# A change to a kernel

A Trainium2 kernel in raw Bass. Each change is traced through the code before it is run; then its result is given, and at the end why.

## The inputs

From the reference program:

~~~python
D_MODEL = 1024
BATCH = 1
SEQ = 512
DEPTH = 2
GRID_W = 64
CTX_LEN = 256
D_SSM = 512
D_FNET = 512
SSM_GROUP = 16
N_SSM_GROUPS = D_SSM // SSM_GROUP
STATE = 64
N_FNET_HEADS = 4
FNET_HEAD = D_FNET // N_FNET_HEADS
D_FF = 2816
N_MOD = 9
EPS = 1e-6
DT_MIN = 1e-3
DT_MAX = 1e-1
POS_BASE = 10000.0
kernel_name = "hybrid_s5_fnet_macaron_adaln_block"
_drawn_inputs = setup_inputs
def setup_inputs(seed: int = 0) -> dict:
    key = jax.random.key(seed)
    ks = jax.random.split(key, 24)
    f32 = jnp.float32
    D = D_MODEL
    G, P, H = N_SSM_GROUPS, STATE, SSM_GROUP
    nrm = lambda k, shape, s: jax.random.normal(k, shape, f32) * s
    n_idx = jnp.arange(P, dtype=f32)
    return {
        "x": nrm(ks[0], (BATCH, SEQ, D), 1.0),
        "c": nrm(ks[1], (BATCH, D), 1.0),
        "ctx": nrm(ks[2], (BATCH, CTX_LEN, D), 1.0),
        "c_ctx": nrm(ks[3], (D,), 1.0),
        "w_ada": nrm(ks[4], (DEPTH, D, N_MOD * D), 0.5 * D ** -0.5),
        "b_ada": nrm(ks[5], (DEPTH, N_MOD * D), 0.01),
        "norm_g": 1.0 + nrm(ks[6], (DEPTH, 6, D), 0.02),
        "ffn1_gu": nrm(ks[7], (DEPTH, D, 2 * D_FF), D ** -0.5),
        "ffn1_down": nrm(ks[8], (DEPTH, D_FF, D), D_FF ** -0.5),
        "ffn2_gu": nrm(ks[9], (DEPTH, D, 2 * D_FF), D ** -0.5),
        "ffn2_down": nrm(ks[10], (DEPTH, D_FF, D), D_FF ** -0.5),
        "w_in": nrm(ks[11], (DEPTH, D, D_SSM + D_FNET), D ** -0.5),
        "w_out": nrm(ks[12], (DEPTH, D_SSM + D_FNET, D), (D_SSM + D_FNET) ** -0.5),
        "ssm_lam_re": -0.5 + nrm(ks[13], (DEPTH, 2, G, P), 0.01),
        "ssm_lam_im": math.pi * n_idx + nrm(ks[14], (DEPTH, 2, G, P), 0.01),
        "ssm_log_dt": jax.random.uniform(ks[15], (DEPTH, 2, G), f32, math.log(DT_MIN), math.log(DT_MAX)),
        "ssm_b_re": nrm(ks[16], (DEPTH, 2, G, P, H), (2 * H) ** -0.5),
        "ssm_b_im": nrm(ks[17], (DEPTH, 2, G, P, H), (2 * H) ** -0.5),
        "ssm_c_re": nrm(ks[18], (DEPTH, 2, G, H, P), 2 ** -0.5),
        "ssm_c_im": nrm(ks[19], (DEPTH, 2, G, H, P), 2 ** -0.5),
        "ssm_d": nrm(ks[20], (DEPTH, D_SSM), 1.0),
        "w_glu": nrm(ks[21], (DEPTH, D_SSM, D_SSM), D_SSM ** -0.5),
        "w_fmix": nrm(ks[22], (DEPTH, N_FNET_HEADS, FNET_HEAD, FNET_HEAD), FNET_HEAD ** -0.5),
    }
def setup_inputs(seed=0):
    import zlib
    import numpy as np
    out = dict(_drawn_inputs(seed))
    spreads = {}
    factors = {'b_ada': 3.746, 'norm_g': 4.388, 'ssm_lam_re': 8.0}
    for name, (base, spread) in spreads.items():
        noise = np.random.default_rng([zlib.crc32(name.encode()), seed]).standard_normal(out[name].shape)
        drawn = base * np.exp(spread * noise) if base else spread * noise
        out[name] = __import__('jax').numpy.asarray(drawn.astype(out[name].dtype))
    for name, factor in factors.items():
        out[name] = (out[name] * factor).astype(out[name].dtype)
    return out
~~~

## The kernel

This version passes the check below. Parts that the changes do not touch are left out, as marked.

~~~python
import math
from contextlib import ExitStack
import numpy as np
import concourse.bass as bass
from concourse import mybir
DEPTH, D, SEQ, CTX = 2, 1024, 512, 256
TOK = SEQ + CTX
FF = 2816
KC = D // 128
FC = FF // 128
NMOD = 9
EPS = 1e-6
GRID_W = 64
# ... lines 14 to 16 left out
NST = 64
T8 = 8
NCH = TOK // T8
CCH = CTX // T8
NPAIR = 16
LD = 2 * NPAIR
QP = NPAIR // HC
# ... lines 24 to 27 left out
RAW_SLOTS, SPLIT_SLOTS = 3, 3
PIECES = 2 * HC
RIDE = 3
TWO_PI = 2 * math.pi
MAGIC = 12582912.0
PI_A, PI_B = 6.28125, 0.0019350051879882812
PI_C = TWO_PI - PI_A - PI_B
# ... lines 35 to 40 left out
def build(nc, x, c, ctx_in, c_ctx, w_ada, b_ada, norm_g, ffn1_gu, ffn1_down, ffn2_gu, ffn2_down, w_in, w_out,
# ... lines 42 to 46 left out
    def sb(name, shape, kb, dt=f32):
        return nc.alloc_sbuf_tensor_at(name, shape, dt, offset=BASE + int(kb * K))
    def sem(name):
        return stack.enter_context(nc.semaphore(name))
    def scratch(name, shape):
        return nc.dram_tensor(name, shape, f32, kind="Internal").ap()
    xT = sb("xT", [128, KC, TOK], 0)
# ... lines 54 to 69 left out
    siluC = keep("siluC", [128, KC, 2])
    skipD = keep("skipD", [128, 2, DEPTH, HC])
    coefA = keep("coefA", [128, KC, 2])
    coefS = keep("coefS", [128, KC, 2])
# ... lines 74 to 79 left out
    P8I = keep("P8I", [128, 2 * LD])
# ... lines 81 to 90 left out
    adaW = sb("adaW", [128, 2, KC, RIDE * 128], 170)
    sq = sb("sq", [128, KC, TOK], 170)
    sgate = sb("sgate", [128, 2, TOK], 194)
# ... lines 94 to 111 stand in the diff
    gt = sb("gt", [128, 2, QP, 128], 8)
    CTr = sb("CTr", [128, LD, GH], 12)
    CTi = sb("CTi", [128, LD, GH], 14)
    BbR = sb("BbR", [128, LD, GH], 16)
# ... lines 116 to 147 left out
    ps = stack.enter_context(nc.psum_tensor("ps", [128, 8, 512], f32))
# ... lines 149 to 159 left out
    dve_chain, pool_chain = sem("dve_chain"), sem("pool_chain")
    counts = {"dve": 0, "pool": 0}
    def dlink(dve, ins):
        counts["dve"] += 1
        ins.then_inc(dve_chain, 1)
    def dsync(dve):
        dve.wait_ge(dve_chain, counts["dve"])
    def plink(pool, ins):
# ... lines 168 to 174 stand in the diff
    ada_sums, fold_made = sem("ada_sums"), sem("fold_made")
    ada_rows = sem("ada_rows")
    ada_turned = sem("ada_turned")
    ada_taken = sem("ada_taken")
# ... lines 179 to 219 left out
    rows = sem("rows")
# ... lines 221 to 280 left out
        F = Section("ffn", FFN_COUNTS)
        F.tag, F.layer, F.tok0, F.ride0, F.base = tag, layer, tok0, ride0, unit
        unit += 6 * (FC // 2)
        F.late = [unit + 1, unit + 2]
        F.gen = Section("gen", GEN_COUNTS) if gen else None
        F.spill = make_spill() if gen else None
        F.late_rides = 0 if ride0 is None else 1
        F.slots = 3 if gen else 4
        F.gu = gu[layer].rearrange("(k p) n -> p k n", p=128)
        F.down = down[layer].rearrange("(f p) n -> p f n", p=128)
        return F
    def make_norm(layer, k, tok0, weight, S=None):
        N = Section("post", {})
        N.spill = S.spill if S else None
        N.layer, N.k, N.tok0, N.weight = layer, k, tok0, weight
        return N
    def make_pre(layer, k, tok0):
        N = Section("pre", {})
        N.layer, N.k, N.tok0, N.sq = layer, k, tok0, sq
        N.banks = (4, 5) if k == 1 else (6, 7)
# ... lines 301 to 304 left out
        M.tag, M.layer, M.base = tag, layer, unit
# ... lines 306 to 327 left out
    pres = [pre_first] + [p[3] for p in plan[:-1]]
    for p, pre, N in zip(plan, pres, [None] + [p[2] for p in plan]):
# ... lines 330 to 332 left out
        pre.after = N
    NU = unit
# ... lines 335 to 342 stand in the diff
        return [(CTX, SEQ)] if tok0 else [(0, TOK // 2), (TOK // 2, TOK // 2)]
    def ps_pair(slot, tok0):
# ... lines 345 to 354 left out
    def split_hi(act, n):
        if n >= NU:
            return
        act.wait_ge(raw_ready[n % RAW_SLOTS], 16 * (n // RAW_SLOTS + 1))
        if n >= SPLIT_SLOTS:
            act.wait_ge(w_used, n - SPLIT_SLOTS + 1)
        nc.scalar.activation(wH[:, n % SPLIT_SLOTS, :], raw[:, n % RAW_SLOTS, :], ACT.Copy).then_inc(w_hi, 1)
    def split_lo(dve, n):
        if n >= NU:
            return
        dve.wait_ge(w_hi, n + 1)
        nc.vector.tensor_tensor(wL[:, n % SPLIT_SLOTS, :], raw[:, n % RAW_SLOTS, :],
                                wH[:, n % SPLIT_SLOTS, :].bitcast(f32), ALU.subtract).then_inc(w_lo, 1)
# ... lines 368 to 374 left out
    def project(tok0, slot, wpairs, xh, xl, shift=0):
        for i, (t0, w) in enumerate(halves(tok0)):
            t0 -= shift
            ins = three([(a, b, xh[:, k, t0:t0 + w], xl[:, k, t0:t0 + w]) for k, (a, b) in enumerate(wpairs)],
                        ps[:, 2 * slot + i, 0:w], True, True)
        return ins
# ... lines 381 to 387 stand in the diff
        order += [(k, u) for u in range(count) for k in range(lead, KC)]
        for k, u in order:
            if u == 0:
                pe.wait_ge(h_lo, KC * pre.nth + k + 1)
            wh, wl = wtile(base + u)
            for i, (t0, w) in enumerate(halves(pre.tok0)):
                ins = three([(wh[:, k, :], wl[:, k, :], hH[:, k, t0:t0 + w], hL[:, k, t0:t0 + w])],
# ... lines 395 to 400 stand in the diff
            load_unit(sp, F.base + i + 1, F.gu[:, :, FF + f * 128:FF + (f + 1) * 128])
        gate_up(0, 0)
        gate_up(1, 2)
# ... lines 404 to 412 left out
        if F.gen:
            sp.wait_ge(e_store, F.gen.n0["e_store"] + 16 * PIECES)
            sp.dma_start(fmixW[:], w_fmix[F.layer].rearrange("n p d -> p n d")).then_inc(fmix_in, 16)
# ... lines 416 to 422 stand in the diff
    AHEAD = 4
    def ride_at(F, s, j):
        q = 2 * s + j - F.late_rides
        return F.ride0 + q if F.ride0 is not None and q >= 0 else None
    def last_ride(F, s):
        return F.ride0 + FFN_RIDES - 1 if F.ride0 is not None and F.late_rides and s == NPH - 2 else None
# ... lines 429 to 435 stand in the diff
        done = ada_step[R % 2]
        before = STEPS * ((R - FIRST_RIDES) // 2)
        w = adaW[:, R % 2]
        stt, ts_ = nc.vector.scalar_tensor_tensor, nc.vector.tensor_scalar
        for i in range(first, last):
# ... lines 441 to 444 left out
            if i == 0 and R > FIRST_RIDES:
                dve.wait_ge(ada_step[(R - 1) % 2], STEPS * ((R - 1 - FIRST_RIDES) // 2) + 4)
            if i == 0:
                dve.wait_ge(ada_ready[R % 2], 16 * ((R - FIRST_RIDES) // 2 + 1))
# ... lines 449 to 463 left out
    def make_fold(dve, R):
        at = fold(R)
        for a in range(1, 4):
            ins = nc.vector.tensor_tensor(at, ident[:, 0:32] if a == 1 else at, ident[:, 32 * a:32 * a + 32], ALU.add)
            if a < 3:
                dlink(dve, ins)
                dsync(dve)
        ins.then_inc(fold_made, 1)
    def ada_block_sums(dve, R):
        n = R - FIRST_RIDES
        dve.wait_ge(ada_step[R % 2], STEPS * (n // 2 + 1))
        if n >= 2:
# ... lines 476 to 486 stand in the diff
        ins.then_inc(ada_used, 1)
    def ada_turn(pe, R, bank, col):
        pe.wait_ge(ada_rows, R + 1)
        nc.tensor.transpose(ps[:, bank, col:col + 128], modrow[:], ident[:]).then_inc(ada_turned, 1)
    def take_rows(act, R, bank, col):
        act.wait_ge(ada_used, R + 1)
        if R >= 1:
            act.wait_ge(ada_turned, R)
        else:
            act.wait_ge(s_id, 5)
        for j in range(RIDE):
            ins = nc.scalar.activation(modrow[32 * j:32 * j + 2, :], ps[32 * j:32 * j + 2, bank, col:col + 128], ACT.Copy)
        ins.then_inc(ada_rows, 1)
    def take_turned(act, R, bank, col):
        act.wait_ge(ada_turned, R + 1)
        nc.scalar.activation(modraw[:, R * RIDE:(R + 1) * RIDE, :],
                             ps[:, bank, col:col + 32 * RIDE].rearrange("p (a b) -> p a b", b=32)[:, :, 0:2], ACT.Copy)\
            .then_inc(ada_taken, 1)
    def ada_columns(pe, R, bank, col):
        pe.wait_ge(ada_sums, R - FIRST_RIDES + 1)
        pe.wait_ge(fold_made, 1 + R // (FIRST_RIDES + FFN_RIDES))
# ... lines 508 to 511 left out
        ins.then_inc(ada_used, 1)
    def take_columns(act, R, bank, col):
        act.wait_ge(ada_used, R + 1)
# ... lines 515 to 518 left out
        ins.then_inc(ada_taken, 1)
    def take_columns_late(dve, R, bank, col):
        dve.wait_ge(ada_used, R + 1)
# ... lines 522 to 524 left out
        ins.then_inc(ada_taken, 1)
# ... lines 526 to 541 left out
    def ffn_tensor(pe, F, pre):
        def gate_up(i, g, ride):
            if g >= F.slots:
                wait_tile(pe, F, g - F.slots)
            if ride is not None:
                ada_columns(pe, ride, 2 * tile_slot(F, g), TOK // 2)
            n = F.base + i
            pe.wait_ge(w_lo, n + 1)
            wh, wl = wtile(n)
            project(F.tok0, tile_slot(F, g), [(wh[:, k, :], wl[:, k, :]) for k in range(KC)], hH, hL).then_inc(w_used, 1)
        def down(i, g, p, between=None):
# ... lines 553 to 571 left out
        def last_down():
# ... lines 573 to 592 left out
            for h, (t0, w) in enumerate(halves(F.tok0)):
                for m in (KC - 2, KC - 1):
# ... lines 595 to 599 left out
                    if h < len(halves(F.tok0)) - 1:
                        ins.then_inc(half_ps, 1)
# ... lines 602 to 608 stand in the diff
                ride = ride_at(F, s, i // 2) if i % 2 == 0 else None
                gate_up(4 + 6 * s + i, 4 + 12 * s + i, ride)
            piece = s - 1 if F.gen and 1 <= s <= PIECES else None
            down(8 + 6 * s, 8 + 12 * s, s, None if piece is None else lambda: gen_turn(pe, F.gen, piece))
# ... lines 613 to 617 left out
    def head_weights(pe, S):
        pe.wait_ge(fmix_in, S.n0["fmix_in"] + 32)
        pe.wait_ge(strip_taken, S.n0["strip_taken"] + PIECES)
        for n in range(HC):
            for a in range(2):
                col = (n % 2) * 256 + a * 128
                ins = nc.tensor.matmul(ps[:, 6 + n // 2, col:col + 128], headDft[:, a, :], fmixW[:, n, :], start=True,
                                       stop=True)
        ins.then_inc(cw_ps, 1)
    def ffn_scalar(act, F, N):
# ... lines 628 to 634 stand in the diff
        def gate(i, g, f, ride):
            act.wait_ge(w_used, F.base + i + 1)
            if ride is not None:
# ... lines 638 to 643 left out
            split_hi(act, F.base + i + 3)
        def up(i, f):
# ... lines 646 to 651 stand in the diff
        for s in range(NPH - 1):
            for j in range(2):
# ... lines 654 to 667 left out
        if N.tok0 == 0:
            square_last(act, N, F)
# ... lines 670 to 675 stand in the diff
            dve.wait_ge(w_used, F.base + i + 1)
            dve.wait_ge(gate_read, F.n0["gate_read"] + f + 1)
# ... lines 678 to 684 left out
            nc.vector.tensor_tensor(midL[:, f % 4, F.tok0:TOK], midF[:, f % 2, F.tok0:TOK],
                                    midH[:, f % 4, F.tok0:TOK].bitcast(f32), ALU.subtract).then_inc(mid_lo, 1)
        def down(i, g, p, ride=None, last=None, following=None):
            for m in range(KC):
# ... lines 689 to 707 left out
                nc.vector.tensor_tensor(sb_pair(yT[:, m, :], F.tok0), ps_pair(tile_slot(F, g + m), F.tok0),
                                        sb_pair(yT[:, m, :], F.tok0), ALU.add).then_inc(down_read, 1)
# ... lines 710 to 744 left out
    def add_first_half(dve, S, m, slot):
        dve.wait_ge(half_ps, 2 * S.post.nth + m - (KC - 2) + 1)
        at = yT[:, m, 0:HALF]
        nc.vector.tensor_tensor(at, ps[:, 2 * slot, 0:HALF], at, ALU.add).then_inc(half_read, 1)
    def add_second_half(dve, m, slot, done):
        at = yT[:, m, HALF:TOK]
        nc.vector.tensor_tensor(at, ps[:, 2 * slot + 1, 0:HALF], at, ALU.add).then_inc(done, 1)
# ... lines 752 to 754 left out
    def gen_sync(sp, l, F):
        sp.wait_ge(x_spill, 16 * F.spill)
        sp.wait_ge(h_lo, KC * F.pre.nth + KC)
        for i, (bt, ct) in enumerate(((b_re, c_re), (b_im, c_im))):
            sp.dma_start(brow[:, i], bt[l].rearrange("d (q g) p h -> (g p) (d q) h", g=2)).then_inc(rows, 16)
            sp.dma_start(crow[:, i], ct[l].rearrange("d (q g) h p -> (g h) (d q) p", g=8)).then_inc(rows, 16)
    def gen_columns(pe, S):
        pe.wait_ge(rows, S.n0["rows"] + 16 * 4)
# ... lines 763 to 769 left out
    def gen_take_columns(act, S):
        act.wait_ge(ct_ps, S.n0["ct_ps"] + 1)
        nc.scalar.activation(CTr[:].rearrange("p t h -> p (t h)"), ps[:, 6, :], ACT.Copy)
        nc.scalar.activation(CTi[:].rearrange("p t h -> p (t h)"), ps[:, 7, :], ACT.Copy, scale=-1.0).then_inc(ct, 1)
# ... lines 774 to 783 left out
    def gen_take_turned(act, l, S, i):
        act.wait_ge(vt_ps, S.n0["vt_ps"] + i + 1)
        nc.scalar.activation(gVT[:].rearrange("p a t c -> p a (t c)"), ps[:, 6:8, :], ACT.Copy).then_inc(vt, 1)
# ... lines 787 to 816 left out
    def gen_take_lags(act, S, i):
# ... lines 818 to 822 left out
        nc.scalar.activation(strip[:, :, cols], ps[:, 6:8, cols], ACT.Copy).then_inc(strip_taken, 1)
    def spill_x(pool, S, pre):
        if pre.after:
# ... lines 826 to 834 stand in the diff
    def reload_x(pool):
        pool.dma_start(xT[:].rearrange("p k t -> p (k t)"), x_d).then_inc(x_back, 16)
    def gen_pool(pool, F):
        l, S = F.layer, F.gen
        tt = nc.gpsimd.tensor_tensor
        spill_x(pool, F, F.pre)
        plink(pool, nc.gpsimd.memset(Bw[:], 0.0))
        def level(i):
            if i == 0:
                return P8R[:, l * LD:(l + 1) * LD], P8I[:, l * LD:(l + 1) * LD]
# ... lines 845 to 850 stand in the diff
            plink(pool, tt(t1, brow[:, a], fr, ALU.mult))
# ... lines 852 to 895 left out
        def skip_lag(q):
# ... lines 897 to 901 left out
            plink(pool, tt(at, at, dterm[:], ALU.add))
            for p in range(QP):
                pool.dma_start(strip_d[l, q].rearrange("h (g w) -> h g w", g=QG)[:, 2 * p:2 * p + 2, :],
# ... lines 905 to 910 stand in the diff
            plink(pool, nc.gpsimd.memset(EG[:, 1, :, 0:1], 0.0))
# ... lines 912 to 994 left out
    def spread_matmuls(pe, bank_ctx, bank_lat, tok0, columns):
        for b in range(tok0 // 128, TOK // 128):
            bank, col = (bank_ctx, b * 128) if b < 2 else (bank_lat, b * 128 - CTX)
# ... lines 998 to 1039 left out
    def pre_spread(pe, N):
        pe.wait_ge(rs_x, N.nth + 1)
        spread_matmuls(pe, *N.banks, N.tok0, rstdX).then_inc(bc_x, 1)
# ... lines 1043 to 1060 left out
    def square_x(act, N, wait_chunk):
        for m in range(KC):
            wait_chunk(m)
            nc.scalar.activation(N.sq[:, m, N.tok0:TOK], xT[:, m, N.tok0:TOK], ACT.Square).then_inc(sq_x, 1)
    def add_shift(act, N, first=0, last=KC):
        for m in range(first, last):
            if m or N.tok0:
                act.wait_ge(h_tmp, KC * N.nth + m + 1)
            for t0, t1, v in token_segments(N.tok0):
                if m == 0 and N.tok0 == 0:
                    if v == CTXV:
                        act.wait_ge(h_tmp_ctx, N.nth + 1)
                    else:
                        act.wait_ge(h_tmp, KC * N.nth + 1)
                ins = nc.scalar.activation(hH[:, m, t0:t1], tmpN[:, m % 2, t0:t1], ACT.Identity,
                                           bias=coefS[:, m, v:v + 1])
                if m == 0 and N.tok0 == 0 and v == CTXV:
                    ins.then_inc(h_hi_ctx, 1)
            ins.then_inc(h_hi, 1)
# ... lines 1080 to 1082 left out
    def g_chunk(layer, i):
        at = (layer * 6 + i) * KC
        return gT[:, at:at + KC].unsqueeze(2).broadcast_to([128, KC, 2])
    def coef_post(dve, N):
        a, b = mod_chunk(N.layer, 3 * N.k + 2)
        dlink(dve, nc.vector.tensor_tensor(coefP[:], a, b, ALU.add))
# ... lines 1089 to 1101 stand in the diff
        b = N.tok0 // 128
        dve.wait_ge(sd_y, N.nth + 1)
# ... lines 1104 to 1121 left out
        columns(dve, N.banks[0], N.tok0, rstdX).then_inc(cols_x, 1)
    def inverse_x(dve, N):
# ... lines 1124 to 1129 stand in the diff
        def scaled(m, t0, t1, v):
            return nc.vector.scalar_tensor_tensor(tmpN[:, m % 2, t0:t1], xT[:, m, t0:t1], coefA[:, m, v:v + 1],
                                                  seg_ps(*N.banks, v), ALU.mult, ALU.mult)
        def low(m, t0, t1, v):
            return nc.vector.scalar_tensor_tensor(hL[:, m, t0:t1], tmpN[:, m % 2, t0:t1], coefS[:, m, v:v + 1],
                                                  hH[:, m, t0:t1].bitcast(f32), ALU.add, ALU.subtract)
        def rest(m):
            dve.wait_ge(h_hi, KC * N.nth + m + 1)
            for t0, t1, v in token_segments(N.tok0):
                ins = low(m, t0, t1, v)
            ins.then_inc(h_lo, 1)
        first = 0
        if N.tok0 == 0:
            c, l = token_segments(0)
            scaled(0, *c).then_inc(h_tmp_ctx, 1)
            scaled(0, *l).then_inc(h_tmp, 1)
            dve.wait_ge(h_hi_ctx, N.nth + 1)
            low(0, *c)
            scaled(1, *c)
            dve.wait_ge(h_hi, KC * N.nth + 1)
            low(0, *l).then_inc(h_lo, 1)
# ... lines 1151 to 1156 stand in the diff
                ins = scaled(m, t0, t1, v)
            ins.then_inc(h_tmp, 1)
            if m >= 1:
                rest(m - 1)
        rest(KC - 1)
# ... lines 1162 to 1168 left out
    def mix_sync(sp, M, pre):
# ... lines 1170 to 1209 left out
        sp.wait_ge(h_lo, KC * pre.nth + KC)
# ... lines 1211 to 1246 left out
        tt = nc.gpsimd.tensor_tensor
# ... lines 1248 to 1269 left out
    def half_k(pe, M, i, n, cols, k0, waits=None, parts=(0, 1)):
        wh, wl = wtile(M.base + n, 256)
        for h, (t0, w) in enumerate(halves(M.tok0)):
# ... lines 1273 to 1280 left out
    def mix_tensor(pe, M, pre):
# ... lines 1282 to 1289 left out
        def state_inputs(q):
# ... lines 1291 to 1296 left out
            for a in range(2):
                for t in range(QT):
                    for g2 in range(2):
                        rows = slice(g2 * NST, (g2 + 1) * NST)
                        bank, col = 4 + 2 * a + t // QP, (t % QP) * NCH
# ... lines 1302 to 1333 left out
        def outputs(q):
# ... lines 1335 to 1347 left out
            for p in range(QP):
                cols = slice(p * NCH + c0, (p + 1) * NCH)
                for d in range(2):
                    t = d * QP + p
                    for a, part in ((0, SR[q]), (1, SI[q])):
                        for g2 in range(2):
                            rows = slice(g2 * NST, (g2 + 1) * NST)
# ... lines 1355 to 1448 left out
    def out_done(eng, M, m, units, even, count):
        if m % 2:
            eng.wait_ge(w_used, M.base + units + m // 2 + 1)
        else:
            eng.wait_ge(even, count)
    INPUT_SEGS = ((0, 0, NCH, slice(0, NCH)), (1, 0, CCH, slice(CCH - 1, None, -1)),
                  (1, CCH, NCH, slice(NCH - 1, CCH - 1, -1)))
    def mix_scalar(act, M, N):
# ... lines 1457 to 1459 left out
        nc.scalar.activation(CW[:].rearrange("p n a d -> p (n a d)"), ps[:, 6:8, :].rearrange("p b c -> p (b c)"),
                             ACT.Copy).then_inc(cw, 1)
# ... lines 1462 to 1494 left out
        def take_channels(n):
# ... lines 1496 to 1500 left out
            nc.scalar.activation(PQ[:, n % 2, 6 - nb:6].rearrange("p b a d -> p (b a d)"),
                                 ps[:, 1:1 + nb // 2, :].rearrange("p b c -> p (b c)"), ACT.Copy).then_inc(pq, 1)
# ... lines 1503 to 1535 left out
        def round_g(q):
            act.wait_ge(y_back[q], M.n0["y_back"] + 16 * QG)
            nc.scalar.activation(hH[:, q, tok0:TOK], G[:, q, 0:T], ACT.Copy).then_inc(g_hi, 1)
        def take_fourier(m):
# ... lines 1540 to 1544 left out
            nc.scalar.activation(sb_pair(yT[:, m, :], tok0), ps_pair(out_tile(i), tok0), ACT.Copy).then_inc(of_read, 1)
# ... lines 1546 to 1589 left out
    def mix_vector(dve, M, pre):
        l, tok0, c0 = M.layer, M.tok0, M.c0
        T = TOK - tok0
        tt = nc.vector.tensor_tensor
# ... lines 1594 to 1601 left out
        def turn(q):
            dve.wait_ge(b_read, M.n0["b_read"] + q + 1)
            dve.wait_ge(set_e[q % 2], M.n0["set_e"] + 16 * (q // 2 + 1))
            if q:
                dve.wait_ge(states, M.n0["states"] + q)
            zr, zi = ZI[q % 2][:, 0], ZI[q % 2][:, 1]
            er, ei = Es[q % 2][:, 0], Es[q % 2][:, 1]
            dlink(dve, tt(za[:], zr, er, ALU.mult))
            dlink(dve, tt(zc[:], zi, er, ALU.mult))
            dsync(dve)
            dlink(dve, tt(zi, zi, ei, ALU.mult))
            dlink(dve, tt(zr, zr, ei, ALU.mult))
            dsync(dve)
            dlink(dve, tt(za[:], za[:], zi, ALU.add))
            tt(zc[:], zc[:], zr, ALU.subtract).then_inc(turned, 1)
        def scan(q):
# ... lines 1618 to 1621 left out
            for t in range(QT):
                col = L0 + (t // QP) * NPAIR + q * QP + t % QP
# ... lines 1624 to 1660 left out
        def rest_g(m):
            dve.wait_ge(g_hi, M.n0["g_hi"] + m + 1)
            tt(hL[:, m, tok0:TOK], G[:, m, 0:T], hH[:, m, tok0:TOK].bitcast(f32), ALU.subtract).then_inc(g_lo, 1)
# ... lines 1664 to 1666 left out
        def cat_rest(m):
            dve.wait_ge(cat_hi, M.n0["cat_hi"] + m + 1)
            tt(by_chunk(hL, m, tok0), zt[:, m, 0:T].rearrange("p (t c) -> p t c", t=T8),
               by_chunk(hH, m, tok0).bitcast(f32), ALU.subtract).then_inc(cat_lo, 1)
        def add_half(m):
# ... lines 1672 to 1678 left out
            tt(at, ps_pair(out_tile(12 + m), tok0), at, ALU.add).then_inc(o_read, 1)
# ... lines 1680 to 1695 left out
        for m in range(KC):
# ... lines 1697 to 1707 left out
            add_half(m)
# ... lines 1709 to 1733 stand in the diff
        nc.gpsimd.memset(modrow[:], 0.0).then_inc(s_id, 1)
        pool.wait_ge(s_id, 3)
        nc.gpsimd.affine_select(out=ident[:], in_=ident[:], compare_op=ALU.not_equal, fill=1.0, base=0,
                                pattern=[[-1, 128]], channel_multiplier=1).then_inc(s_id, 1)
        nc.gpsimd.memset(ones[:, 1:2], EPS).then_inc(s_id, 1)
        pool.wait_ge(s_id, 5)
        plink(pool, nc.gpsimd.tensor_tensor(mask[:], ident[:, 0:GH], ident[:, 32:32 + GH], ALU.add))
# ... lines 1741 to 1751 stand in the diff
        pe.wait_ge(s_dt, 1)
        nc.tensor.transpose(ps[:, 6, 0:128], prow[:, 0, :], ident[:])
        nc.tensor.transpose(ps[:, 6, 128:256], prow[:, 5, :], ident[:])
        nc.tensor.transpose(ps[:, 6, 256:352], prow[0:96, 1, :], ident[0:96, 0:96])
        nc.tensor.transpose(ps[:, 6, 384:416], prow[0:32, 4, :], ident[0:32, 0:32])
# ... lines 1757 to 1789 stand in the diff
        nc.scalar.activation(lamT[:].rearrange("p a c -> p (a c)"), ps[:, 6, 0:256], ACT.Copy).then_inc(s_lam, 1)
        nc.scalar.activation(gT[:], ps[:, 6, 256:352], ACT.Copy).then_inc(s_parT, 1)
# ... lines 1792 to 1842 stand in the diff
            rows = SEQ // GRID_W
            if m < 4:
# ... lines 1845 to 1852 stand in the diff
        d(tt(t0, sh, sh, ALU.mult))
        d(ts_(cs, t0, -2.0, 1.0, ALU.mult, ALU.add))
        dlink(dve, nc.vector.memset(LkR[:, 0, :], 1.0))
# ... lines 1856 to 1858 left out
        def product(o_r, o_i, ar, ai, br, bi):
# ... lines 1860 to 1863 left out
            dlink(dve, tt(o_r, t0, t1, ALU.subtract))
            d(tt(o_i, t2, t3, ALU.add))
# ... lines 1866 to 1875 stand in the diff
        d(tt(t1, li, li, ALU.mult))
        d(tt(t0, t0, t1, ALU.add))
        d(nc.vector.reciprocal(lt[:, 11, :], t0))
# ... lines 1879 to 1885 left out
        product(lt[:, 13, :], lt[:, 14, :], lt[:, 15, :], lt[:, 16, :], lt[:, 15, :], lt[:, 16, :])
        dlink(dve, tt(t0, lt[:, 13, :], lt[:, 13, :], ALU.mult))
        d(tt(t1, lt[:, 14, :], lt[:, 14, :], ALU.mult))
# ... lines 1889 to 1902 stand in the diff
        for b in range(4):
            if b >= 2:
                pe.wait_ge(s_ocp, b - 1)
            for m in range(KC):
                bank = 4 + 2 * (b % 2) + m // 4
                ins = nc.tensor.transpose(ps[:, bank, (m % 4) * 128:(m % 4) * 128 + 128],
                                          xT[:, m, CTX + b * 128:CTX + (b + 1) * 128], ident[:])
            ins.then_inc(s_ops, 1)
    def end_scalar(act, N):
        for b in range(4):
            act.wait_ge(s_ops, b + 1)
            bank = 4 + 2 * (b % 2)
            nc.scalar.activation(ostage[:, b, :], ps[:, bank:bank + 2, :].rearrange("p b c -> p (b c)"), ACT.Copy)\
                .then_inc(s_ocp, 1)
    def end_sync(sp):
        for b in range(4):
            sp.wait_ge(s_ocp, b + 1)
            sp.dma_start(out[0, b * 128:(b + 1) * 128, :], ostage[:, b, :]).then_inc(s_out, 16)
        sp.wait_ge(s_out, 64)
    with stack:
# ... lines 1923 to 1947 left out
            end_tensor(pe, plan[-1][2])
# ... lines 1949 to 1955 stand in the diff
                if nxt:
# ... lines 1957 to 1978 left out
def shape_tables():
# ... lines 1980 to 1982 left out
    def code(n):
        ang = (np.arange(n, dtype=np.float32)[:, None] * omega[None, :]).astype(np.float32)
# ... lines 1985 to 1989 left out
    def rows(m):
# ... lines 1991 to 2013 left out
~~~

## The check

Each version is built for the chip and then run in the instruction-level simulator with its race detector on. The run must end, and the outputs must be finite and agree with the reference within bounds. A version can fail by a data race, a semaphore race, a deadlock, NaN or inf, wrong values, a read of memory that it has not written, or a refusal by the build. The simulator fills memory that was never written with NaN and refuses most reads of bytes that still belong to an earlier tile.

## Change 1, to the kernel above

~~~diff
--- before.py
+++ after.py
@@ -94,18 +94,18 @@
     midF = sb("midF", [128, 2, TOK], 200)
     tmpN = sb("tmpN", [128, 2, TOK], 200)
     adaP = sb("adaP", [128, RIDE * 128], 206)
-    modrow = sb("modrow", [128, 128], 206)
+    modrow = sb("modrow", [128, 128], 84)
     sumY = sb("sumY", [128, TOK], 194)
     xin = sb("xin", [128, 6, D], 146)
-    sq_first = sb("sq_first", [128, KC, TOK], 146)
-    ada_early = [adaW[:, 0], adaW[:, 1]] + [sb(f"ada_early{i}", [128, KC, RIDE * 128], 24 + 12 * i)[:] for i in range(4)]
-    ada_early += ada_early[0:2]
+    sq_first = sb("sq_first", [128, KC, TOK], 24)
+    ada_early = [adaW[:, 0], adaW[:, 1]] + [sb(f"ada_early{i}", [128, KC, RIDE * 128], kb)[:]
+                                            for i, kb in enumerate((48, 60, 134, 122, 146, 158))]
     prow = sb("prow", [128, 6, 128], 122)
     pdt = sb("pdt", [128, 4], 125)
     posR = sb("posR", [128, 4, SEQ // GRID_W], 125.25)
     posC = sb("posC", [128, 4, GRID_W], 125.5)
-    lamT = sb("lamT", [128, 2, 128], 127)
-    lt = sb("lt", [128, 20, 2 * LD], 129)
+    lt = sb("lt", [128, 20, 2 * LD], 194)
+    lamT = sb("lamT", [128, 2, 128], 199)
     gV = sb("gV", [128, 2, QP, 128], 0)
     gVT = sb("gVT", [128, 2, QP, 128], 0)
     gW = sb("gW", [128, 2, QP, 128], 4)
@@ -168,7 +168,7 @@
         counts["pool"] += 1
         ins.then_inc(pool_chain, 1)
         pool.wait_ge(pool_chain, counts["pool"])
-    ada_first = [sem(f"ada_first{i}") for i in range(6)]
+    ada_first = [sem(f"ada_first{i}") for i in range(8)]
     ada_ready = [sem("ada_ready0"), sem("ada_ready1")]
     ada_step = [sem("ada_step0"), sem("ada_step1")]
     ada_used = sem("ada_used")
@@ -335,8 +335,8 @@
     s_par, s_dt, s_xin, s_pos, s_id = sem("s_par"), sem("s_dt"), sem("s_xin"), sem("s_pos"), sem("s_id")
     s_exp, s_lam, s_parps, s_parT, s_silu, s_lamps = (sem("s_exp"), sem("s_lam"), sem("s_parps"), sem("s_parT"),
                                                       sem("s_silu"), sem("s_lamps"))
-    s_xps, s_xctx, s_red, s_trig = sem("s_xps"), sem("s_xctx"), sem("s_red"), sem("s_trig")
-    s_ops, s_ocp, s_out, s_xlat = sem("s_ops"), sem("s_ocp"), sem("s_out"), sem("s_xlat")
+    s_xps, s_pow, s_red, s_trig = sem("s_xps"), sem("s_pow"), sem("s_red"), sem("s_trig")
+    s_ops, s_ocp, s_out, s_xlat, s_xctx = sem("s_ops"), sem("s_ocp"), sem("s_out"), sem("s_xlat"), sem("s_xctx")
     def seg_ps(bank_ctx, bank_lat, vec):
         return ps[:, bank_lat, 0:SEQ] if vec == LAT else ps[:, bank_ctx, 0:CTX]
     def halves(tok0):
@@ -381,7 +381,7 @@
     def wtile(n, cols=128):
         s = n % SPLIT_SLOTS
         return (wH[:, s, :].rearrange("p (k c) -> p k c", c=cols), wL[:, s, :].rearrange("p (k c) -> p k c", c=cols))
-    def first_groups(pe, base, count, pre):
+    def first_groups(pe, base, count, pre, between=None):
         pe.wait_ge(w_lo, base + count)
         lead = KC - 3
         order = [(k, u) for k in range(lead) for u in range(count)]
@@ -395,6 +395,8 @@
                             ps[:, 2 * u + i, 0:w], k == 0, k == KC - 1)
             if k == KC - 1:
                 ins.then_inc(w_used, 1)
+            if between and (u == count - 1 if k < lead else k == KC - 1):
+                between(k if k < lead else lead + u)
     def ffn_sync(sp, F):
         def gate_up(f, i):
             load_unit(sp, F.base + i, F.gu[:, :, f * 128:(f + 1) * 128])
@@ -416,7 +418,7 @@
             sp.dma_start(headDft[:], dft_head).then_inc(fmix_in, 16)
     RIDES = NMOD * KC // RIDE
     FIRST_RIDES = 8
-    COEF_RIDES = 2 * KC // RIDE + 1
+    START_RIDES = 4
     FFN_RIDES = 20
     LAST_RIDE_CHUNK = 5
     EARLY = 10
@@ -429,7 +431,7 @@
     def ada_source(layer, ride_in_layer):
         return w_ada[layer].rearrange("(k p) n -> p k n", p=128)[:, :, bass.ds(ride_in_layer * (RIDE * 128), RIDE * 128)]
     def ada_dma(act, R):
-        act.wait_ge(ada_used, R - 1)
+        act.wait_ge(ada_used, R - 1 if R >= FIRST_RIDES + 2 else R - FIRST_RIDES + 1)
         act.dma_start(adaW[:, R % 2, :, :], ada_source(*divmod(R, RIDES))).then_inc(ada_ready[R % 2], 16)
     STEPS = 2 * KC
     def ada_steps(dve, R, first, last):
@@ -476,11 +478,9 @@
             dve.wait_ge(ada_used, R - 1)
         nc.vector.tensor_reduce(block_sums(R), adaW[:, R % 2, 0:2].rearrange("p k (b i) -> p (k b) i", i=32),
                                 mybir.AxisListType.X, ALU.add, apply_transpose=True).then_inc(ada_sums, 1)
-    def ada_ride(pe, R, bank, col, between=None):
-        pe.wait_ge(ada_first[R % 6], 16 * (R // 6 + 1))
+    def ada_ride(pe, R, bank, col):
+        pe.wait_ge(ada_first[R], 16)
         for k in range(KC):
-            if between and k == KC // 2:
-                between()
             for j in range(RIDE):
                 ins = nc.tensor.matmul(ps[32 * j:32 * j + 2, bank, col:col + 128], siluC[:, k, :],
                                        ada_early[R][:, k, j * 128:(j + 1) * 128], start=k == 0, stop=k == KC - 1)
@@ -602,7 +602,30 @@
                     elif m == KC - 2:
                         ins.then_inc(down_ready, 1)
             ins.then_inc(w_used, 2)
-        first_groups(pe, F.base, 3, pre)
+        def late_ride(R):
+            pe.wait_ge(ada_taken, R - 1)
+            ada_ride(pe, R, 4 + R % 2, 0)
+        def late_rides(place):
+            if place == 0:
+                late_ride(4)
+            elif place == 1:
+                ada_turn(pe, 4, 4, 128)
+                late_ride(5)
+            elif place == 2:
+                ada_turn(pe, 5, 5, 128)
+            elif place == 3:
+                late_ride(6)
+            elif place == 4:
+                ada_turn(pe, 6, 4, 128)
+                late_ride(7)
+            elif place == 5:
+                ada_turn(pe, 7, 5, 128)
+        if F.ride0 == FIRST_RIDES:
+            first_groups(pe, F.base, 2, pre, late_rides)
+            pe.wait_ge(ada_taken, FIRST_RIDES)
+            gate_up(2, 2, None)
+        else:
+            first_groups(pe, F.base, 3, pre)
         gate_up(3, 3, None)
         for s in range(NPH - 1):
             for i in range(4):
@@ -628,7 +651,7 @@
         def next_ride(R):
             if R < F.ride0 + FFN_RIDES:
                 ada_dma(act, R)
-        if F.ride0 is not None:
+        if F.ride0 is not None and F.ride0 != FIRST_RIDES:
             act.wait_ge(h_lo, KC * F.pre.nth + KC)
             next_ride(F.ride0)
             next_ride(F.ride0 + 1)
@@ -646,6 +669,8 @@
             act.wait_ge(up_read, F.n0["up_read"] + f + 1)
             nc.scalar.activation(midH[:, f % 4, F.tok0:TOK], midF[:, f % 2, F.tok0:TOK], ACT.Copy).then_inc(mid_hi, 1)
             split_hi(act, F.base + i + 3)
+        if F.ride0 == FIRST_RIDES:
+            act.wait_ge(s_pow, 1)
         for j in range(2):
             gate(2 * j, 2 * j, j, None)
             up(2 * j + 1, j)
@@ -670,6 +695,8 @@
     def ffn_vector(dve, F):
         if F.ride0 == FIRST_RIDES + FFN_RIDES:
             make_fold(dve, F.ride0)
+        if F.ride0 == FIRST_RIDES:
+            dve.wait_ge(ada_used, FIRST_RIDES)
         for m in range(KC):
             nc.vector.memset(yT[:, m, F.tok0:TOK], 0.0).then_inc(down_read, 1)
         def up(i, g, f):
@@ -826,9 +853,8 @@
             wait_x(pool, pre.after, POOL_CHUNKS[-1])
             wait_x(pool, pre.after, DVE_CHUNKS[-1])
         else:
-            pool.wait_ge(s_xctx, KC)
             pool.wait_ge(s_xlat, KC)
-            pool.wait_ge(ada_first[(FIRST_RIDES - 1) % 6], 32)
+            pool.wait_ge(ada_used, FIRST_RIDES - 1)
         pool.dma_start(x_d, xT[:].rearrange("p k t -> p (k t)")).then_inc(x_spill, 16)
         pool.wait_ge(x_spill, 16 * S.spill)
         pool.wait_ge(h_lo, KC * pre.nth + KC)
@@ -845,6 +871,7 @@
             t = piv_top if i == NPIV - 1 else piv_low[:, i - 1]
             return t[:, 0, :], t[:, 1, :]
         pool.wait_ge(rows, S.n0["rows"] + 16 * 4)
+        pool.wait_ge(s_pow, 1)
         fr, fi = (x[:, l * LD:(l + 1) * LD].unsqueeze(2).broadcast_to([128, LD, GH]) for x in (cfR, cfI))
         t1, t2 = (gt[:, i].rearrange("p a c -> p (a c)").rearrange("p (t h) -> p t h", h=GH) for i in range(2))
         for a, b, o, op in ((0, 1, BbR, ALU.subtract), (1, 0, BbI, ALU.add)):
@@ -905,6 +932,8 @@
                                strip[32 * p:32 * p + GH]).then_inc(strip_store, 16)
         def phases(i):
             q, d = divmod(i, 2)
+            if i == 0:
+                pool.wait_ge(ada_turned, FIRST_RIDES)
             if i:
                 pool.wait_ge(e_store, S.n0["e_store"] + 16 * i)
             plink(pool, nc.gpsimd.memset(EG[:, 0, :, 0:1], 1.0))
@@ -1089,13 +1118,15 @@
         dsync(dve)
         dlink(dve, nc.vector.scalar_tensor_tensor(coefP[:], coefP[:], N.weight, g_chunk(N.layer, 2 * N.k + 1),
                                                   ALU.mult, ALU.mult))
-    def coef_pre(dve, N):
+    def coef_pre(dve, N, first=0, last=KC):
+        m = slice(first, last)
         a, b = mod_chunk(N.layer, 3 * N.k + 1)
-        dlink(dve, nc.vector.tensor_tensor(coefA[:], a, b, ALU.add))
+        dlink(dve, nc.vector.tensor_tensor(coefA[:, m], a[:, m], b[:, m], ALU.add))
         dsync(dve)
-        dlink(dve, nc.vector.scalar_tensor_tensor(coefA[:], coefA[:], 1.0, g_chunk(N.layer, 2 * N.k), ALU.add, ALU.mult))
+        dlink(dve, nc.vector.scalar_tensor_tensor(coefA[:, m], coefA[:, m], 1.0, g_chunk(N.layer, 2 * N.k)[:, m], ALU.add,
+                                                  ALU.mult))
         a, b = mod_chunk(N.layer, 3 * N.k)
-        dlink(dve, nc.vector.tensor_tensor(coefS[:], a, b, ALU.add))
+        dlink(dve, nc.vector.tensor_tensor(coefS[:, m], a[:, m], b[:, m], ALU.add))
     def post_vector(dve, N, S):
         dve.wait_ge(ss_y, N.nth + 1)
         columns(dve, 0, N.tok0, rstd).then_inc(cols_y, 1)
@@ -1124,6 +1155,7 @@
         dve.wait_ge(sd_x, N.nth + 1)
         b = N.tok0 // 128
         nc.vector.reciprocal(rstdX[:, b:6], rstdX[:, b:6]).then_inc(rs_x, 1)
+    LATE_COEFS = {4: (5, 7), 7: (6, 8)}
     def pre_vector(dve, N):
         dve.wait_ge(bc_x, N.nth + 1)
         dsync(dve)
@@ -1151,6 +1183,10 @@
             scaled(1, *l).then_inc(h_tmp, 1)
             first = 2
         for m in range(first, KC):
+            if N.after is None and m in LATE_COEFS:
+                dve.wait_ge(ada_taken, LATE_COEFS[m][0])
+                coef_pre(dve, N, m, LATE_COEFS[m][1])
+                dsync(dve)
             if m >= 2:
                 dve.wait_ge(h_lo, KC * N.nth + m - 1)
             for t0, t1, v in token_segments(N.tok0):
@@ -1709,25 +1745,18 @@
             if m % 2 and m < KC - 1:
                 split_lo(dve, M.base + 17 + m // 2)
     def start_sync(sp):
-        rows = "l d (q g) p -> (l d q) (g p)"
-        sp.dma_start(prow[0:64, 0, :], lam_re.rearrange(rows, g=2)).then_inc(s_par, 16)
-        sp.dma_start(prow[64:128, 0, :], lam_im.rearrange(rows, g=2)).then_inc(s_par, 16)
-        sp.dma_start(prow[0:96, 1, :], norm_g.rearrange("l i (m p) -> (l i m) p", p=128)).then_inc(s_par, 16)
+        sp.dma_start(xin[:, 0:2, :], ctx_in[0].rearrange("(b p) d -> p b d", p=128)).then_inc(s_xctx, 16)
+        sp.dma_start(xin[:, 2:6, :], x[0].rearrange("(b p) d -> p b d", p=128)).then_inc(s_xin, 16)
+        sp.dma_start(prow[8:16, 4, :], c_ctx.rearrange("(m p) -> m p", p=128)).then_inc(s_par, 16)
         for l in range(DEPTH):
             sp.dma_start(prow[0:72, 2 + l, :], b_ada[l].rearrange("(m p) -> m p", p=128)).then_inc(s_par, 16)
-        sp.dma_start(prow[0:8, 4, :], c.rearrange("a (m p) -> (a m) p", p=128)).then_inc(s_par, 16)
-        sp.dma_start(prow[8:16, 4, :], c_ctx.rearrange("(m p) -> m p", p=128)).then_inc(s_par, 16)
         sp.dma_start(prow[16:24, 4, :], ssm_d.rearrange("l (m p) -> (l m) p", p=128)).then_inc(s_par, 16)
         swapped = prow[24:32, 4, :].rearrange("r (p g h) -> r p g h", g=2, h=GH)
         dv = ssm_d.rearrange("l (q p g h) -> g (l q) p h", p=QP, g=2, h=GH)
         for g in range(2):
             sp.dma_start(swapped[:, :, g, :], dv[1 - g]).then_inc(s_par, 16)
-        for h in range(2):
-            sp.dma_start(pdt[64 * h:64 * h + 64, 0:2], log_dt.rearrange("l d (q g) -> (l d q) g", g=2)).then_inc(s_par, 16)
         sp.dma_start(posR[:], pos_row).then_inc(s_pos, 16)
         sp.dma_start(posC[:], pos_col).then_inc(s_pos, 16)
-        sp.dma_start(xin[:, 0:2, :], ctx_in[0].rearrange("(b p) d -> p b d", p=128)).then_inc(s_xin, 16)
-        sp.dma_start(xin[:, 2:6, :], x[0].rearrange("(b p) d -> p b d", p=128)).then_inc(s_xin, 16)
     def start_pool(pool):
         nc.gpsimd.memset(ident[:], 0.0).then_inc(s_id, 1)
         nc.gpsimd.memset(ones[:], 1.0).then_inc(s_id, 1)
@@ -1741,11 +1770,11 @@
         plink(pool, nc.gpsimd.tensor_tensor(mask[:], mask[:], ident[:, 64:64 + GH], ALU.add))
         plink(pool, nc.gpsimd.tensor_tensor(mask[:], mask[:], ident[:, 96:96 + GH], ALU.add))
         for R in range(FIRST_RIDES):
-            if R == 2:
-                pool.wait_ge(s_xin, 32)
-            if R >= 6:
-                pool.wait_ge(ada_used, R - 5)
-            pool.dma_start(ada_early[R], ada_source(0, R)).then_inc(ada_first[R % 6], 16)
+            if R == 0:
+                pool.wait_ge(s_xctx, 16)
+            elif R == 5:
+                pool.wait_ge(s_xlat, KC)
+            pool.dma_start(ada_early[R], ada_source(0, R)).then_inc(ada_first[R], 16)
     def start_tensor(pe):
         pe.wait_ge(s_id, 5)
         pe.wait_ge(s_par, 16 * 12)
@@ -1757,33 +1786,37 @@
         for l in range(DEPTH):
             ins = nc.tensor.transpose(ps[:, 7, 128 * l:128 * l + 72], prow[0:72, 2 + l, :], ident[0:72, 0:72])
         ins.then_inc(s_parps, 1)
-        pe.wait_ge(s_xin, 32)
+        pe.wait_ge(s_xctx, 16)
+        pe.wait_ge(s_xin, 16)
         for m in range(KC):
             if m >= 2:
-                pe.wait_ge(s_xctx, m - 1)
                 pe.wait_ge(s_xlat, m - 1)
             for b in range(6):
                 bank, col = (2 * (m % 2), b * 128) if b < 2 else (2 * (m % 2) + 1, b * 128 - CTX)
                 ins = nc.tensor.transpose(ps[:, bank, col:col + 128], xin[:, b, m * 128:(m + 1) * 128], ident[:])
             ins.then_inc(s_xps, 1)
-        pe.wait_ge(s_xctx, KC)
+        pe.wait_ge(s_silu, 2)
         pe.wait_ge(s_xlat, KC)
-        pe.wait_ge(s_silu, 2)
+        ada_ride(pe, 0, 0, 0)
         pe.wait_ge(s_parT, 3)
         pe.wait_ge(s_lam, 1)
         pre_tensor(pe, pres[0])
-        for R in range(FIRST_RIDES):
-            if R == 2:
-                pre_spread(pe, pres[0])
-            if R >= 4:
-                pe.wait_ge(ada_rows, R - 3)
-            turn = lambda: ada_turn(pe, R - 1, 4 + (R - 1) % 2, 128 * ((R - 1) // 2))
-            ada_ride(pe, R, R % 4, 0, turn if R == COEF_RIDES else None)
-            if R and R != COEF_RIDES:
-                turn()
-        ada_turn(pe, FIRST_RIDES - 1, 4 + (FIRST_RIDES - 1) % 2, 128 * ((FIRST_RIDES - 1) // 2))
-        pe.wait_ge(ada_taken, FIRST_RIDES)
+        ada_ride(pe, 1, 1, 0)
+        ada_turn(pe, 0, 4, 0)
+        pre_spread(pe, pres[0])
+        ada_ride(pe, 2, 2, 0)
+        ada_turn(pe, 1, 5, 0)
+        ada_ride(pe, 3, 3, 0)
+        ada_turn(pe, 2, 4, 128)
+        ada_turn(pe, 3, 5, 128)
     def start_scalar(act):
+        rows = "l d (q g) p -> (l d q) (g p)"
+        for h in range(2):
+            act.dma_start(pdt[64 * h:64 * h + 64, 0:2], log_dt.rearrange("l d (q g) -> (l d q) g", g=2)).then_inc(s_par, 16)
+        act.dma_start(prow[0:64, 0, :], lam_re.rearrange(rows, g=2)).then_inc(s_par, 16)
+        act.dma_start(prow[64:128, 0, :], lam_im.rearrange(rows, g=2)).then_inc(s_par, 16)
+        act.dma_start(prow[0:96, 1, :], norm_g.rearrange("l i (m p) -> (l i m) p", p=128)).then_inc(s_par, 16)
+        act.dma_start(prow[0:8, 4, :], c.rearrange("a (m p) -> (a m) p", p=128)).then_inc(s_par, 16)
         act.wait_ge(s_par, 16 * 12)
         nc.scalar.activation(pdt[:, 2:4], pdt[:, 0:2], ACT.Exp).then_inc(s_exp, 1)
         act.wait_ge(s_parps, 1)
@@ -1792,51 +1825,49 @@
         nc.scalar.activation(adaB[:].rearrange("p (l m) -> p l m", l=DEPTH),
                              ps[:, 7, 0:256].rearrange("p (l m) -> p l m", l=DEPTH)[:, :, 0:72], ACT.Copy).then_inc(s_parT, 1)
         nc.scalar.activation(skipD[:].rearrange("p g l q -> p (g l q)"), ps[:, 6, 400:416], ACT.Copy).then_inc(s_parT, 1)
-        for v in range(2):
-            nc.scalar.activation(siluC[:, :, v], ps[:, 6, 384 + 8 * v:392 + 8 * v], ACT.Silu).then_inc(s_silu, 1)
         act.wait_ge(s_lam, 1)
         nc.scalar.activation(lt[:, 0, :], lamT[:, 1, 0:64], ACT.Exp).then_inc(s_trig, 1)
         nc.scalar.activation(r8[:], lamT[:, 1, 0:64], ACT.Exp, scale=float(T8)).then_inc(s_trig, 1)
+        for v in range(2):
+            nc.scalar.activation(siluC[:, :, v], ps[:, 6, 384 + 8 * v:392 + 8 * v], ACT.Silu).then_inc(s_silu, 1)
         act.wait_ge(s_red, 1)
         nc.scalar.activation(lt[:, 3, :], lt[:, 2, :], ACT.Sin).then_inc(s_trig, 1)
         nc.scalar.activation(lt[:, 4, :], lt[:, 2, :], ACT.Sin, scale=0.5).then_inc(s_trig, 1)
-        for m in range(KC):
-            act.wait_ge(s_xps, m + 1)
-            nc.scalar.activation(xT[:, m, 0:CTX], ps[:, 2 * (m % 2), 0:CTX], ACT.Copy).then_inc(s_xctx, 1)
-        act.wait_ge(s_xctx, KC)
         square_x(act, pres[0], lambda m: act.wait_ge(s_xlat, m + 1))
         root(act, rstdX, pres[0].tok0, pres[0].nth, cols_x, sd_x)
-        for R in range(FIRST_RIDES):
-            if R == FIRST_RIDES - 1:
-                add_shift(act, pres[0], 0, 1)
-            if R != COEF_RIDES:
-                take_rows(act, R, R % 4, 0)
-            if R:
-                take_turned(act, R - 1, 4 + (R - 1) % 2, 128 * ((R - 1) // 2))
-            if R == COEF_RIDES:
-                take_rows(act, R, R % 4, 0)
-            if R < SPLIT_SLOTS:
-                split_hi(act, R)
-        take_turned(act, FIRST_RIDES - 1, 4 + (FIRST_RIDES - 1) % 2, 128 * ((FIRST_RIDES - 1) // 2))
+        take_rows(act, 0, 0, 0)
+        split_hi(act, 0)
+        take_rows(act, 1, 1, 0)
+        take_turned(act, 0, 4, 0)
+        split_hi(act, 1)
+        take_rows(act, 2, 2, 0)
+        take_turned(act, 1, 5, 0)
+        split_hi(act, 2)
+        take_rows(act, 3, 3, 0)
+        take_turned(act, 2, 4, 128)
+        take_turned(act, 3, 5, 128)
+        add_shift(act, pres[0], 0, 2)
+        take_rows(act, 4, 4, 0)
+        add_shift(act, pres[0], 2, 3)
+        take_turned(act, 4, 4, 128)
+        take_rows(act, 5, 5, 0)
+        add_shift(act, pres[0], 3, 4)
+        take_turned(act, 5, 5, 128)
+        ada_dma(act, FIRST_RIDES)
+        ada_dma(act, FIRST_RIDES + 1)
+        add_shift(act, pres[0], 4, 5)
+        take_rows(act, 6, 4, 0)
+        add_shift(act, pres[0], 5, 6)
+        take_turned(act, 6, 4, 128)
+        add_shift(act, pres[0], 6, 8)
+        take_rows(act, 7, 5, 0)
+        take_turned(act, 7, 5, 128)
     def start_vector(dve):
         tt, ts_, stt = nc.vector.tensor_tensor, nc.vector.tensor_scalar, nc.vector.scalar_tensor_tensor
-        dve.wait_ge(s_exp, 1)
-        tt(prow[:, 5, :].rearrange("p (g s) -> p g s", g=2), prow[:, 0, :].rearrange("p (g s) -> p g s", g=2),
-           pdt[:, 2:4].unsqueeze(2).broadcast_to([128, 2, NST]), ALU.mult).then_inc(s_dt, 1)
-        dve.wait_ge(s_lam, 1)
-        ang = lamT[:, 1, 64:128]
         def d(ins):
             dlink(dve, ins)
             dsync(dve)
-        d(ts_(lt[:, 1, :], ang, 1.0 / TWO_PI, MAGIC, ALU.mult, ALU.add))
-        d(ts_(lt[:, 1, :], lt[:, 1, :], MAGIC, None, ALU.subtract))
-        d(stt(lt[:, 2, :], lt[:, 1, :], -PI_A, ang, ALU.mult, ALU.add))
-        d(stt(lt[:, 2, :], lt[:, 1, :], -PI_B, lt[:, 2, :], ALU.mult, ALU.add))
-        d(stt(lt[:, 2, :], lt[:, 1, :], -PI_C, lt[:, 2, :], ALU.mult, ALU.add))
-        ts_(lt[:, 2, :], lt[:, 2, :], 3.1415925, -3.1415925, ALU.min, ALU.max).then_inc(s_red, 1)
-        dve.wait_ge(s_id, 5)
-        make_fold(dve, FIRST_RIDES)
-        for m in range(KC):
+        def take_x(m):
             dve.wait_ge(s_xps, m + 1)
             if m == 0:
                 dve.wait_ge(s_pos, 32)
@@ -1845,8 +1876,24 @@
                 pos = posR[:, m, :].unsqueeze(2).broadcast_to([128, rows, GRID_W])
             else:
                 pos = posC[:, m - 4, :].unsqueeze(1).broadcast_to([128, rows, GRID_W])
+            nc.vector.tensor_copy(xT[:, m, 0:CTX], ps[:, 2 * (m % 2), 0:CTX])
             tt(xT[:, m, CTX:TOK].rearrange("p (r c) -> p r c", c=GRID_W),
                ps[:, 2 * (m % 2) + 1, 0:SEQ].rearrange("p (r c) -> p r c", c=GRID_W), pos, ALU.add).then_inc(s_xlat, 1)
+        dve.wait_ge(s_exp, 1)
+        tt(prow[:, 5, :].rearrange("p (g s) -> p g s", g=2), prow[:, 0, :].rearrange("p (g s) -> p g s", g=2),
+           pdt[:, 2:4].unsqueeze(2).broadcast_to([128, 2, NST]), ALU.mult).then_inc(s_dt, 1)
+        for m in range(2):
+            take_x(m)
+        dve.wait_ge(s_lam, 1)
+        ang = lamT[:, 1, 64:128]
+        d(ts_(lt[:, 1, :], ang, 1.0 / TWO_PI, MAGIC, ALU.mult, ALU.add))
+        d(ts_(lt[:, 1, :], lt[:, 1, :], MAGIC, None, ALU.subtract))
+        d(stt(lt[:, 2, :], lt[:, 1, :], -PI_A, ang, ALU.mult, ALU.add))
+        d(stt(lt[:, 2, :], lt[:, 1, :], -PI_B, lt[:, 2, :], ALU.mult, ALU.add))
+        d(stt(lt[:, 2, :], lt[:, 1, :], -PI_C, lt[:, 2, :], ALU.mult, ALU.add))
+        ts_(lt[:, 2, :], lt[:, 2, :], 3.1415925, -3.1415925, ALU.min, ALU.max).then_inc(s_red, 1)
+        for m in range(2, KC):
+            take_x(m)
         dve.wait_ge(s_trig, 4)
         mag, sn, sh, cs = lt[:, 0, :], lt[:, 3, :], lt[:, 4, :], lt[:, 5, :]
         t0, t1, t2, t3 = (lt[:, 6 + i, :] for i in range(4))
@@ -1866,10 +1913,17 @@
         for k in range(2, T8 + 1):
             a, b = (k + 1) // 2, k // 2
             product(LkR[:, k, :], LkI[:, k, :], LkR[:, a, :], LkI[:, a, :], LkR[:, b, :], LkI[:, b, :])
-            if k == 5:
+            if k == 4:
                 flip_rows(dve, pres[0])
             elif k == 6:
                 inverse_x(dve, pres[0])
+        for n in range(SPLIT_SLOTS):
+            split_lo(dve, n)
+        dve.wait_ge(s_parT, 3)
+        dve.wait_ge(ada_taken, START_RIDES)
+        coef_pre(dve, pres[0], 0, 4)
+        pre_vector(dve, pres[0])
+        make_fold(dve, FIRST_RIDES)
         lr, li = lamT[:, 0, 0:64], lamT[:, 0, 64:128]
         d(ts_(lt[:, 10, :], LkR[:, 1, :], -1.0, None, ALU.add))
         dlink(dve, tt(t0, lr, lr, ALU.mult))
@@ -1889,14 +1943,7 @@
         d(tt(t0, t0, t1, ALU.add))
         d(ts_(t0, t0, -0.5, 1.5, ALU.mult, ALU.add))
         dlink(dve, tt(P8R[:], lt[:, 13, :], t0, ALU.mult))
-        dlink(dve, tt(P8I[:], lt[:, 14, :], t0, ALU.mult))
-        dsync(dve)
-        for n in range(SPLIT_SLOTS):
-            split_lo(dve, n)
-        dve.wait_ge(s_parT, 3)
-        dve.wait_ge(ada_taken, 2 * KC // RIDE + 1)
-        coef_pre(dve, pres[0])
-        pre_vector(dve, pres[0])
+        tt(P8I[:], lt[:, 14, :], t0, ALU.mult).then_inc(s_pow, 1)
     def end_tensor(pe, N):
         wait_x(pe, N, POOL_CHUNKS[-1])
         wait_x(pe, N, DVE_CHUNKS[-1])
@@ -1949,7 +1996,6 @@
         @block.scalar
         def _(act):
             start_scalar(act)
-            add_shift(act, pres[0], 1)
             for kind, S, N, nxt in plan:
                 (ffn_scalar if kind == "ffn" else mix_scalar)(act, S, N)
                 post_scalar(act, N, S)
~~~

### Trace

1. The diff, in order.
 - Addresses: `modrow` 206→84, `sq_first` 146→24. `ada_early` 2..7 go to 48, 60, 134, 122, 146, 158; `lt` to 194, `lamT` to 199.
 - `ada_first`: 8 semaphores, not 6. `s_pow` is new, and `s_xctx` becomes a DMA semaphore.
 - `first_groups` gains `between`; `START_RIDES` replaces `COEF_RIDES`; the `ada_dma` wait changes; `ada_ride` loses its callback.
 - `ffn_tensor`: rides 4..7 run inside the first groups on banks 4 and 5, with count 2, then `gate_up(2, 2, None)`.
 - `ffn_scalar` skips two rides and waits `s_pow`. `ffn_vector` waits `ada_used` 8. Pool gets new waits in spill, gen and phases.
 - `coef_pre` takes a chunk range, `LATE_COEFS` is added, and the start functions are reordered. The ctx copy goes to VectorE, and `add_shift(act, pres[0], 1)` leaves the plan loop.

2. Are the new SBUF addresses disjoint in time? `lt` is 20·64·4 = 5120 bytes, so 194..199; `lamT` is 1024 bytes, 199..200. `adaW` ends at 194 and `tmpN` begins at 200, so neither touches them. `sgate` (6 KiB from 194) does overlap. Its writer is the gate on ScalarE, and ahead of all gates stands `act.wait_ge(s_pow, 1)`, incremented by the last VectorE op that reads `lt`. `sumY` is written later still. That overlap is closed.

3. Ride weights. R=5 (122..134) covers `prow`, `pdt`, `posR`, `posC`. Pool waits `s_xlat` 8 first. `s_xlat` follows all position reads and `s_xps`, which follows the parameter transposes on TensorE; the VectorE read of `pdt` also precedes. R=6 and 7 cover `xin` (146..170), whose transposes are finished by the same wait, since Pool passes it at R=5. R=4 (134..146) needs nothing printed, and R=0,1 lie in 170..194, clear of `xin`.

4. Who else holds 24..72, 122..146 and 84? The declarations of `hH`, `hL`, `yT`, `EG` are left out. The guards cover the pre buffers: `pre_vector` starts only after `ada_taken` 4, when rides 2 and 3 (48..72) are consumed and `sq_first` has been summed (`bc_x`). The `yT` memsets wait `ada_used` 8, and `EG` waits `ada_turned` 8. ScalarE writes `midH` after `take_turned(7...)` in its own queue, and VectorE writes `midL` after `ada_used` 8. An occupant of 84 before ride 7 cannot be excluded from printed lines.

5. Parameter counts. SP issues 1 (`c_ctx`) + 2 + 1 + 2 = 6 DMAs on `s_par`; ScalarE issues 2 + 2 + 1 + 1 = 6. Twelve match `16 * 12`, and every waiter wants the full total, so partial completions cannot meet the wait. `s_xctx` and `s_xin` each carry one DMA and are waited at 16; TensorE waits both. Each `ada_first[R]` has one DMA, waited at 16. The Trainium skill, "DMA: Bandwidth & Descriptors", says only the full count proves landing, which these respect.

6. Input to `xT`. VectorE waits `s_xps` m+1, copies bank 2·(m%2), adds bank 2·(m%2)+1, then increments `s_xlat`. For m=2 TensorE waits `s_xlat` 1, which covers both reads because VectorE is FIFO; m=7 waits 6. ScalarE's square waits `s_xlat` m+1, also behind the copy. VectorE blocks in `take_x(0)` only after its `s_dt` increment, so TensorE proceeds. `s_red` follows `s_lam`, so no cycle forms there.

7. Start rides. Ride 0 writes bank 0 after `s_xlat` 8. It sits before `pre_tensor`; the sum bank is left out, though the visible column read uses `N.banks[0]`, 6. Silu and parameter reads of banks 6 and 7 precede through `s_silu` 2, `s_parT` 3, `s_lam` 1. Turn 2 rewrites bank 4 at column 128: it waits `ada_rows` 3, and ScalarE did `take_turned(0)` before `take_rows(2)`. Turn 3 waits `ada_rows` 4, behind `take_turned(1)`. No bank collision arises, the "PSUM" page's rule being per bank and quadrant.

8. Late rides in banks. Groups with count 2 use banks 0..3; turn 3's `ada_rows` 4 has released bank 3. Ride 4 writes bank 4 after `ada_taken` 3, i.e. after `take_turned(2)`. Ride 5 waits 4, ride 6 waits 5, ride 7 waits 6: each time the last reader of its bank is counted. Turns wait `ada_rows` R+1, so the row read has ended. `gate_up(2)` on banks 4,5 waits `ada_taken` 8. First-matmul clearing in banks 4 and 5 leaves the open groups in 0..3 alone.

9. Can TensorE, ScalarE and VectorE lock? VectorE stops at m=4 for `ada_taken` 5 with `h_lo` = 3. TensorE reaches place 0 with `h_lo` 1 and runs ride 4; place 1 needs `h_lo` 2. ScalarE has done shifts 0,1, then takes rows 4, so turn 4 runs. Shift 2 needs `h_tmp` 3, given at m=2; `take_turned(4)` then makes 5. VectorE resumes.

10. Onward: place 2 needs `h_lo` 3, already there, and `ada_rows` 6; `take_rows(5)` follows `take_turned(4)`. Shift 3 has `h_tmp` 4. `take_turned(5)` gives 6 before VectorE asks at m=7. Place 3 needs `h_lo` 4, from `rest(3)` at m=4. Shift 4 then `take_rows(6)`: ride 6 does not depend on shift 4's successor. Place 4 needs `h_lo` 5, from `rest(4)` at m=5; ScalarE's shift 4 supplies `h_hi` 5. Shifts 6,7 feed `h_lo` 8, unit 0 completes, turn 7 meets `ada_rows` 8. Place 6 does nothing. The chain runs out.

11. Are coefficients ready by value? Ride R covers chunks 3R..3R+2. Four rides give 0..11: all shifts and scale chunks 0..3, matching `coef_pre(..., 0, 4)`. Ride 4 gives 12..14, scales 4..6, matching `(5, 7)`; ride 5 gives 15, scale 7, matching `(6, 8)`. Writes of `coefS[:, 4:7]` are disjoint from ScalarE's reads of earlier columns, and `dsync` precedes `scaled(4)`.

12. `ada_dma(8)` waits `ada_used` 1 and `ada_dma(9)` waits 2, which are exactly the readers of `adaW` slots 0 and 1. Ride 10 still waits 9. `adaP` no longer shares bytes with `modrow`.

13. Removed waits. The `s_id` wait before `make_fold` is carried by `s_xps`, since TensorE waited `s_id` 5. The fold still precedes ride 8's `fold_made` wait without needing it. Pool's first use of `cfR` and the P8 powers waits `s_pow`. `x_d` is spilled after `s_xlat` 8, and xT is overwritten only after `h_lo` 8. VectorE's `ada_used` 8 wait depends on TensorE alone, past `h_lo` 8, so it ends.

14. Weighing. No printed line yields a fault; counts, banks and the three-engine interleave close. The riskiest new access is `modrow` at 84, written by ScalarE until ride 7 while gen begins; `pool.wait_ge(ada_turned, FIRST_RIDES)` closes the visible sharer. The remaining doubt lies in unprinted addresses. The forecast is a pass.

Verdict before the run: it passes the check (chance of passing: 82 in 100).

### Result

The version passed the check. It also gave the right result on a Trainium2 chip.

## Why change 1 passed

A near version failed with a semaphore race:

~~~text
SemaphoreRace: Pool (I-1086) waits for semaphore $222 s_xin >= 16, which can be met by SP (I-166) (incremented it to 16) and also by SP (I-167) (incremented it to 32): on hardware the wait may pass after either.
~~~

From that version to this one (the hunks that bear on the fault; one other is left out):

~~~diff
--- before.py
+++ after.py
@@ -337,5 +337,5 @@
                                                       sem("s_silu"), sem("s_lamps"))
     s_xps, s_pow, s_red, s_trig = sem("s_xps"), sem("s_pow"), sem("s_red"), sem("s_trig")
-    s_ops, s_ocp, s_out, s_xlat = sem("s_ops"), sem("s_ocp"), sem("s_out"), sem("s_xlat")
+    s_ops, s_ocp, s_out, s_xlat, s_xctx = sem("s_ops"), sem("s_ocp"), sem("s_out"), sem("s_xlat"), sem("s_xctx")
     def seg_ps(bank_ctx, bank_lat, vec):
         return ps[:, bank_lat, 0:SEQ] if vec == LAT else ps[:, bank_ctx, 0:CTX]
@@ -1746,5 +1746,5 @@
                 split_lo(dve, M.base + 17 + m // 2)
     def start_sync(sp):
-        sp.dma_start(xin[:, 0:2, :], ctx_in[0].rearrange("(b p) d -> p b d", p=128)).then_inc(s_xin, 16)
+        sp.dma_start(xin[:, 0:2, :], ctx_in[0].rearrange("(b p) d -> p b d", p=128)).then_inc(s_xctx, 16)
         sp.dma_start(xin[:, 2:6, :], x[0].rearrange("(b p) d -> p b d", p=128)).then_inc(s_xin, 16)
         sp.dma_start(prow[8:16, 4, :], c_ctx.rearrange("(m p) -> m p", p=128)).then_inc(s_par, 16)
@@ -1772,5 +1772,5 @@
         for R in range(FIRST_RIDES):
             if R == 0:
-                pool.wait_ge(s_xin, 16)
+                pool.wait_ge(s_xctx, 16)
             elif R == 5:
                 pool.wait_ge(s_xlat, KC)
@@ -1787,5 +1787,6 @@
             ins = nc.tensor.transpose(ps[:, 7, 128 * l:128 * l + 72], prow[0:72, 2 + l, :], ident[0:72, 0:72])
         ins.then_inc(s_parps, 1)
-        pe.wait_ge(s_xin, 32)
+        pe.wait_ge(s_xctx, 16)
+        pe.wait_ge(s_xin, 16)
         for m in range(KC):
             if m >= 2:
~~~

The easiest break is the split load of `xin`. SP issues the ctx and x DMAs back to back, and Pool is written to start the load of ride 0 after the ctx part alone. In the near version both DMAs incremented `s_xin`, and Pool waited `pool.wait_ge(s_xin, 16)`. The message names that pair: SP (I-166) takes it to 16, SP (I-167) to 32, and the wait may pass after either.

The Trainium skill, "DMA: Bandwidth & Descriptors", gives the chip rule. Each of up to 16 engines posts its own increment, so two DMAs in flight on one semaphore can fill a count of 16 together before the first has landed.

Here ctx increments `s_xctx` and x increments `s_xin`. Pool waits `pool.wait_ge(s_xctx, 16)`, and TensorE waits both at 16 before its transposes. Each wait is the full count of its only DMA. The near version's TensorE wait for 32 was the full total of both; the intermediate 16 was the fault.

In that Pool branch ride 0 writes `adaW[:, 0]` at 170, above `xin`, which ends at 170, so the wait there paces the load. Harm to values from the near version was not run and looks unlikely.

The trace in hindsight. Step 5 decided it: "`s_xctx` and `s_xin` each carry one DMA and are waited at 16". Its twelve `s_par` DMAs recount as 6 + 6.

Step 1 is loose in "leaves the plan loop": the removed `add_shift(act, pres[0], 1)` stood before that loop, which changes nothing in the argument. Step 13 is false in "depends on TensorE alone". Ride 7 follows `pe.wait_ge(ada_taken, R - 1)`, that is 6, and ScalarE increments `ada_taken`. The interleave in steps 9 and 10 covers that dependence, so the conclusion stands.

Steps 4 and 14 rest on left-out addresses: the buffers near 24 to 72, 122 to 146 and 84. Step 2's "written later still" for `sumY`, and step 7's sum bank, also rest on left-out lines. The pass settles these doubts for the simulator, and the reported chip run gave the right result.

To carry over. When a change makes one consumer wait for only the first of several DMAs, check that this DMA has its own semaphore; an intermediate count on a semaphore shared by DMAs in flight does not say which one has landed.
